# A change to a kernel

A Trainium2 kernel in raw Bass. Each change is traced through the code before it is run; then its result is given, and at the end why.

## The inputs

From the reference program:

~~~python
D_MODEL = 1024
BATCH = 1
SEQ = 512
DEPTH = 1
HEAD_DIM = 64
N_DIFF_HEADS = 4
DIFF_V_DIM = 2 * HEAD_DIM
N_SB_HEADS = 8
DIFF_QK_WIDTH = N_DIFF_HEADS * 2 * HEAD_DIM
DIFF_V_WIDTH = N_DIFF_HEADS * DIFF_V_DIM
SB_WIDTH = N_SB_HEADS * HEAD_DIM
MIX_WIDTH = DIFF_V_WIDTH + SB_WIDTH
QKV_WIDTH = 2 * DIFF_QK_WIDTH + DIFF_V_WIDTH + 3 * SB_WIDTH
QKV_SPLITS = (DIFF_QK_WIDTH, 2 * DIFF_QK_WIDTH, 2 * DIFF_QK_WIDTH + DIFF_V_WIDTH,
              2 * DIFF_QK_WIDTH + DIFF_V_WIDTH + SB_WIDTH,
              2 * DIFF_QK_WIDTH + DIFF_V_WIDTH + 2 * SB_WIDTH)
D_FF = 2816
CONV_WIDTH = 3
N_BUCKETS = 32
MAX_DISTANCE = 128
Q_BLOCK = 128
RMS_EPS = 1e-6
MIX_WIDTH_2 = D_MODEL
NSA_HEADS = MIX_WIDTH_2 // 2 // HEAD_DIM
NSA_KV_HEADS = 2
SWA_HEADS = MIX_WIDTH_2 // 2 // HEAD_DIM
SWA_KV_HEADS = 2
CMP_BLOCK = 32
CMP_STRIDE = 16
CMP_HIDDEN = 256
SEL_BLOCK = 64
SEL_TOPK = 16
SEL_Q_CHUNK = 64
NSA_WINDOW = 512
SWA_WINDOW = 128
BAND_BLOCK = 128
N_NSA_BRANCHES = 3
def setup_inputs(seed=0):
    out = dict(first_inputs(seed))
    for name, value in second_inputs(seed + 1).items():
        if name != "x":
            out[name + "_2"] = value
    return out
def setup_inputs(seed=0):
    import zlib
    import numpy as np
    out = dict(_drawn_inputs(seed))
    spreads = {}
    factors = {'lambda_q1': 3.721,
     'lambda_k1': 2.7,
     'lambda_q2': 64.0,
     'conv_b': 6.533,
     'cmp_k_pos_2': 27.021,
     'cmp_k_b1_2': 64.0,
     'cmp_v_b1_2': 21.551,
     'swa_sinks_2': 6.992}
    for name, (base, spread) in spreads.items():
        noise = np.random.default_rng([zlib.crc32(name.encode()), seed]).standard_normal(out[name].shape)
        drawn = base * np.exp(spread * noise) if base else spread * noise
        out[name] = jnp.asarray(drawn.astype(out[name].dtype))
    for name, factor in factors.items():
        out[name] = (out[name] * factor).astype(out[name].dtype)
    return out
~~~

## The kernel

This version passes the check below. Parts that the changes do not touch are left out, as marked.

~~~python
from contextlib import ExitStack
import math
import numpy as np
import concourse.bass as bass
from concourse import mybir
F32 = mybir.dt.float32
F32R = mybir.dt.float32r
I32 = mybir.dt.int32
ALU = mybir.AluOpType
ACT = mybir.ActivationFunctionType
AX_X = mybir.AxisListType.X
P = 128
T = 512
TB = T // P
D = 1024
KC = D // P
HD = 64
# ... lines 18 to 20 left out
RING = 6
AHEAD = RING - 1
DEEP = 4
# ... lines 24 to 30 left out
CMP_BLOCK, CMP_STRIDE, CMP_HID = 32, 16, 256
NCMP = (T - CMP_BLOCK) // CMP_STRIDE + 1
# ... lines 33 to 77 left out
    order += [U_MIX + (17 + CMP_AT[name] if name in CMP_AT else MIX_AT[name]) for name in FILL2_TASKS]
    return order + [U_WO2 + j for j in WO_ORDER] + list(range(U_UP3, N_UNITS))
MIX_AT = {n: i for i, n in enumerate(("q0", "q1", "q2", "q3", "ks", "kw", "kc", "vc",
                                      "qb0", "qb1", "qb2", "qb3", "kb"))}
CMP_AT = {f"{n}{t}": 4 * s + t for s, n in enumerate(("cmp_k", "cmp_v")) for t in range(4)}
MIX_FIRST = ["ks", "kw", "q0", "q1"]
FILL2_TASKS = (["kc", "vc", "q2"] + [f"cmp_k{t}" for t in range(4)] + ["q3"]
               + [f"cmp_v{t}" for t in range(4)] + ["kb", "qb0", "qb1", "qb2", "qb3"])
ORDER = unit_order()
def fill2_unit(name):
    return U_FILL2 + FILL2_TASKS.index(name)
def chunk_unit(ci):
    return (4 if ci < 4 else 8) + ci
CHUNK_BANK = [4, 5, 7, 6] + [7 - ci % 2 for ci in range(4, 16)]
EVAC2 = [n for n in MIX_FIRST + FILL2_TASKS if n in MIX_AT]
BANK2 = {"ks": 0, "kw": 1, "q0": 2, "q1": 3, "vc": 7}
NAT_BANK = [4, 5, 7, 2]
TURN_ORDER = [[c if kind == "diff" else 4 + c for kind, c in GROUPS1], [0, 1, 2, 3, 4, 6, 5, 7]]
FILL2 = [4] * 48 + [6] * 4 + [0] + [6] * 4 + [0] + [3] * 8 + [0] + [3] * 8 + [0] + [3] * 8
FILL2 = FILL2 + [(0, 4), 0] + [(0, 4), (3, 0)] * 5 + [(3, 12), (12, 6), 6]
def fill2_steps(name):
    return sum(12 if n in CMP_AT else 24 for n in FILL2_TASKS[:FILL2_TASKS.index(name) + 1])
def filled(table, count):
    total = 0
    for n, f in enumerate(table):
        total += sum(f) if isinstance(f, tuple) else f
        if total >= count:
            return n
    raise AssertionError(count)
FILL1 = ([7] * 8 + [8] * 4) * 2 + [7] * 8 + [6] * 4 + [5] * 4 + [4] * 3
FILL1 = FILL1 + [(0, 4)] * 2 + [(3, 4)] * 4 + [(3, 12), (12, 6)]
def turn_steps(g):
    return 4 * (g + 1) + 3 * max(0, g - 1)
NEXT_LATE = {14: 46, 15: 49}
def bucket_runs():
    exact = N_BUCKETS // 2
    runs = [(b, b, b) for b in range(exact)]
    d = np.arange(exact, T)
    large = exact + (np.log(d.astype(np.float32) / exact) / math.log(MAX_DISTANCE / exact)
                     * (N_BUCKETS - exact)).astype(np.int32)
    large = np.minimum(large, N_BUCKETS - 1)
    for b in range(exact, N_BUCKETS):
        at = d[large == b]
        if len(at):
            runs.append((b, int(at[0]), int(at[-1])))
    return runs
def build(nc, weights, x_t, params, rows, table_t, bias_line, out_t):
    with ExitStack() as top:
        def sem(name):
            return top.enter_context(nc.semaphore(name))
        def sb(name, shape, dtype=F32, ctx=top):
            return ctx.enter_context(nc.sbuf_tensor(name, shape, dtype))
        row = sb("row", [P, N_ROW])
        epsc = sb("epsc", [P, 1])
        rcol = sb("rcol", [P, TB])
        sb("gap0", [P, 8])
        w_hi = sb("w_hi", [P, RING, UNIT], F32R)
        with ExitStack() as scope:
            stage = sb("stage", [P, RING, UNIT], ctx=scope)
# ... lines 137 to 149 stand in the diff
        with ExitStack() as scope:
            Y2 = sb("Y2", [P, KC, T], ctx=scope)
        H_hi = sb("H_hi", [P, KC, T], F32R)
        H_lo = sb("H_lo", [P, KC, T], F32R)
        with ExitStack() as scope:
            A = sb("A", [P, FC, T], ctx=scope)
            A_hi = sb("A_hi", [P, DEEP, T], F32R, scope)
            A_lo = sb("A_lo", [P, DEEP, T], F32R, scope)
            conv = sb("conv", [P, 2, 2, T], ctx=scope)
        with ExitStack() as scope:
            with ExitStack() as inner:
                kp_hi_flat = sb("kp_hi", [P, 2 * T], F32R, inner)
                kp_lo_flat = sb("kp_lo", [P, 2 * T], F32R, inner)
            L1 = sb("L1", [P, 2, T], ctx=scope)
            scratch = sb("scratch", [P, 2 * T], ctx=scope)
            with ExitStack() as inner:
                C = sb("C", [P, 8, T], ctx=inner)
            with ExitStack() as inner:
                K_f = sb("K_f", [P, 2, T], ctx=inner)
                QF = sb("QF", [P, 6, T], ctx=inner)
                B_f = sb("B_f", [P, T], ctx=inner)
                QB = sb("QB", [P, 4, T], ctx=inner)
            with ExitStack() as inner:
                T_hi = sb("T_hi", [P, KC, T], F32R, inner)
            QK = sb("QK", [P, 16, T], ctx=scope)
            V = sb("V", [P, 2, TB, T], ctx=scope)
            O = sb("O", [P, TB, D], ctx=scope)
            with ExitStack() as inner:
                T_lo = sb("T_lo", [P, KC, T], F32R, inner)
            strip = sb("strip", [P, 8, T], ctx=scope)
            L0 = sb("L0", [P, 2, T], ctx=scope)
            ident_r = sb("ident_r", [P, P], F32R, scope)
            mask_r = sb("mask_r", [P, P], F32R, scope)
            cdist = sb("cdist", [P, P], ctx=scope)
            kc2 = sb("kc2", [P, 64], ctx=scope)
            hid = sb("hid", [P, 2, 2, 2 * NCMP], ctx=scope)
        W, WT = sq, tmp
        line = O[0:N_DIFF, 0, 0:LINE]
        kpair = V[:, 1, 0:2, :]
        def as_windows(t):
            return t[:, 0:16 * 2 * NCMP].rearrange("p (j n) -> p j n", j=16)
        kp_hi, kp_lo = as_windows(kp_hi_flat), as_windows(kp_lo_flat)
        kp = as_windows(scratch)
        def LM(m, n):
            return (L0, L1)[m][:, n % 2, :]
        def hidden(s):
            return QF[0:2 * NCMP, 0, s * CMP_HID:(s + 1) * CMP_HID]
        HOME2 = {"ks": K_f[:, 0, :], "kw": K_f[:, 1, :], "kb": B_f[:, :], "kc": QF[:, 0, :], "vc": QF[:, 1, :]}
        for r in range(4):
            HOME2[f"q{r}"], HOME2[f"qb{r}"] = QF[:, 2 + r, :], QB[:, r, :]
        vc4 = QF[:, 0, :]
        def cmp_L(g):
            return L1[:, g, :]
        def cmp_PT(h):
            return scratch[:, bass.ts(h, P)]
        def swa_strip(h):
            home = V[:, 1, h // 2, :]
            return home[:, (h % 2) * 256:(h % 2 + 1) * 256]
        PS = top.enter_context(nc.psum_tensor("PS", [P, 8, T], F32))
        def pc(name, k, n=1):
            a, _ = PARAMS[name]
            return par[:, a + k:a + k + n]
        loaded = [sem(f"loaded{i}") for i in range(RING)]
        hi_done = sem("hi_done")
        lo_done = sem("lo_done")
        unit_done = sem("unit_done")
        x_loaded = [sem(f"x_loaded{i}") for i in range(4)]
# ... lines 217 to 222 stand in the diff
        out_done = sem("out_done")
        block = top.enter_context(nc.Block())
        y_done = [sem(f"y_done{i}") for i in range(3)]
        unit_end = {}
        _ended = 0
        for _u in range(N_UNITS):
            _last = [(U_DN1, 0), (U_DN2, 1), (U_DN3, 2)]
            _of = [i for d, i in _last if d + FC - 2 <= _u < d + FC]
            if _of:
                unit_end[_u] = (y_done[_of[0]], KC)
            else:
                _ended += 1
                unit_end[_u] = (unit_done, _ended)
        def wait_unit(eng, u):
            done, count = unit_end[u]
            eng.wait_ge(done, count)
        norm_summed = sem("norm_summed")
        norm_log = sem("norm_log")
        norm_inverse = sem("norm_inverse")
        STAT = 6
        norms = []
        class Norm:
            def __init__(self, name, at, kind, src, before=None, stay=(), order=range(KC)):
                self.name, self.at, self.src, self.before, self.stay, self.order = name, at, src, before, stay, order
                self.total = rstd[:, :] if before is None else conv[:, 0, 0, :]
                if before is None and at > 1:
                    self.ready = sem(f"{name}_ready")
                self.fold = kind == "fold"
                self.adds = KC - 1 if self.fold else KC - 3 if kind == "final" else KC - 2
                self.banks = (2, 4) if kind == "final" else (STAT, 2)
                self.passed = 1 if self.fold else 2
                for other in norms:
                    self.passed += other.passes
# ... lines 256 to 261 stand in the diff
                    self.done = sem(f"{name}_done")
                else:
                    self.scaled = sem(f"{name}_scaled")
                if kind == "post":
                    self.x_done = sem(f"{name}_x_done")
            def wait_ready(self, eng, k):
                if self.at == 1:
                    eng.wait_ge(x_loaded[k // 2] if k else x0_loaded, 16)
                elif self.before is None:
                    eng.wait_ge(self.ready, k + 1)
                else:
                    eng.wait_ge(self.before.x_done, k + 1)
            def place(self, k):
                return PS[:, k, :] if k in self.stay else self.src[:, k, :]
        n_attn_pre = Norm("attn_pre", 1, "fold", X)
        n_attn_post = Norm("attn_post", 2, "post", QK, stay=(KC - 1,))
        n_ffn_pre = Norm("ffn_pre", 3, "fold", X, n_attn_post)
        n_ffn_post = Norm("ffn_post", 4, "post", Y2, stay=[k for k in range(KC) if k not in MOVED])
        n_ffn1 = Norm("ffn1", 5, "fold", X, n_ffn_post)
        n_mix = Norm("mix", 6, "fold", X)
        n_ffn2 = Norm("ffn2", 7, "fold", X, order=WO_ORDER)
        n_final = Norm("final", 8, "final", X)
        def halves():
            return [slice(0, T // 2), slice(T // 2, T)]
        def act_square(act, n, k, src):
            if k >= 2:
                act.wait_ge(n.added, max(1, k - 2))
            if n.fold or k < KC - 1:
                act.activation(sq[:, k % 2, :], src, ACT.Square).then_inc(n.squared, 1)
            else:
                for cols in halves():
                    act.activation(sq[:, k % 2, cols], src[:, cols], ACT.Square).then_inc(n.squared, 1)
        def dve_add(dve, n, k):
            dve.wait_ge(n.squared, k + 1)
            if k >= 2:
# ... lines 297 to 321 stand in the diff
                act.activation(rstd[:, cols], PS[:, n.banks[half], cols], ACT.Ln, bias=epsc[:, 0:1]).then_inc(norm_log, 1)
                act.wait_ge(norm_log, count)
                act.activation(rstd[:, cols], rstd[:, cols], ACT.Exp, scale=-0.5).then_inc(norm_inverse, 1)
        def act_fold(act, n, k):
            n.wait_ready(act, k)
            c = n.order[k]
            act.activation(H_hi[:, c, :], X[:, c, :], ACT.Copy, scale=pc(n.name, c)).then_inc(n.hi, 1)
        def act_norm(act, n):
            for k in range(KC):
                act_square(act, n, k, X[:, k, :])
            act_inverse(act, n)
        def dve_fold(dve, n, k):
            dve.wait_ge(n.hi, k + 1)
            c = n.order[k]
            dve.scalar_tensor_tensor(out=H_lo[:, c, :], in0=X[:, c, :], scalar=pc(n.name, c),
                                     in1=H_hi[:, c, :].bitcast(F32), op0=ALU.mult,
                                     op1=ALU.subtract).then_inc(n.done, 1)
# ... lines 339 to 344 stand in the diff
            for part in ([range(units - late), range(units - late, units)] if late else [range(units)]):
                pe.wait_ge(lo_done, u0 + part[-1] + 1)
                for k in range(KC):
                    pe.wait_ge(n.hi, k + 1)
                    c = n.order[k]
                    for j in part:
                        for w in (w_hi, w_lo):
                            pe.matmul(PS[:, j, :], w[:, (u0 + j) % RING, bass.ts(c, P)], H_hi[:, c, :],
                                      start=(k == 0 and w is w_hi), stop=False)
            for j in range(units):
                for k in range(KC):
                    if j == 0:
                        pe.wait_ge(n.done, k + 1)
                    c = n.order[k]
                    m = pe.matmul(PS[:, j, :], w_hi[:, (u0 + j) % RING, bass.ts(c, P)], H_lo[:, c, :],
                                  start=False, stop=(k == KC - 1))
                m.then_inc(unit_done, 1)
        def dve_post(dve, n):
            for half, cols in enumerate(halves()):
                dve.wait_ge(norm_inverse, n.passed - 1 + half)
                dve.scalar_tensor_tensor(out=tmp[:, 0, cols], in0=n.place(0)[:, cols], scalar=pc(n.name, 0),
                                         in1=rstd[:, cols], op0=ALU.mult, op1=ALU.mult).then_inc(n.scaled, 1)
                dve.wait_ge(n.scaled, half + 1)
                add = dve.tensor_tensor(X[:, 0, cols], X[:, 0, cols], tmp[:, 0, cols], ALU.add)
            add.then_inc(n.x_done, 1)
            for k in range(1, KC):
                if k >= 2:
                    dve.wait_ge(n.x_done, k - 1)
                dve.scalar_tensor_tensor(out=tmp[:, k % 2, :], in0=n.place(k), scalar=pc(n.name, k),
                                         in1=rstd[:, :], op0=ALU.mult, op1=ALU.mult).then_inc(n.scaled, 1)
                dve.wait_ge(n.scaled, k + 2)
                dve.tensor_tensor(X[:, k, :], X[:, k, :], tmp[:, k % 2, :], ALU.add).then_inc(n.x_done, 1)
        def split_matmul(pe, out, w_slot, w_cols, h_hi, h_lo, first, last, skip=False):
            a, b = w_hi[:, w_slot, w_cols], w_lo[:, w_slot, w_cols]
            pe.matmul(out, a, h_hi, start=first, stop=False, skip_group_check=skip)
            pe.matmul(out, a, h_lo, start=False, stop=False, skip_group_check=skip)
            return pe.matmul(out, b, h_hi, start=False, stop=last, skip_group_check=skip)
        def pe_chunk(pe, slot, bank, hi=H_hi, lo=H_lo):
            for k in range(KC):
                m = split_matmul(pe, PS[:, bank, :], slot, bass.ts(k, P), hi[:, k, :], lo[:, k, :],
                                 k == 0, k == KC - 1)
            m.then_inc(unit_done, 1)
        def pe_token_unit(pe, u, t, banks, width, free=None):
            for tb in range(TB):
                for kk in range(2):
                    k = 2 * t + kk
                    wh = w_hi[:, u % RING, kk * T:kk * T + width]
                    wl = w_lo[:, u % RING, kk * T:kk * T + width]
                    hh, hl = H_hi[:, k, bass.ts(tb, P)], H_lo[:, k, bass.ts(tb, P)]
                    o = PS[:, banks[tb], 0:width]
                    if free and kk == 0 and tb in free:
                        pe.wait_ge(*free[tb])
                    pe.matmul(o, hh, wh, start=(k == 0), stop=False)
                    pe.matmul(o, hh, wl, start=False, stop=False)
                    m = pe.matmul(o, hl, wh, start=False, stop=(k == KC - 1))
            m.then_inc(unit_done, 1)
        def act_hi(act, u):
            if u < N_UNITS:
                slot = u % RING
                act.wait_ge(loaded[slot], 16 * (u // RING + 1))
                act.activation(w_hi[:, slot, :], stage[:, slot, :], ACT.Copy).then_inc(hi_done, 1)
        def act_next(act, u):
            act_hi(act, u + AHEAD)
        def pool_lo(pool, u):
            slot = u % RING
            pool.wait_ge(hi_done, u + 1)
            for half in range(2):
                cols = bass.ts(half, T)
                lo = pool.tensor_tensor(w_lo[:, slot, cols], stage[:, slot, cols], w_hi[:, slot, cols].bitcast(F32),
                                        ALU.subtract)
# ... lines 415 to 425 left out
        def pe_ffn(pe, inst, u_up, u_dn, norm):
# ... lines 427 to 434 left out
            for f in range(FC - 2):
# ... lines 436 to 438 left out
                for at, m in enumerate(FIRST_ORDER if f == 0 else range(KC)):
                    if f == 0 and at in (2, 4, 6):
                        pe.wait_ge(zs, z0 + 2 * FC - 6 + at)
                    mm = split_matmul(pe, PS[:, m, :], slot, bass.ts(m, P), A_hi[:, f % DEEP, :], A_lo[:, f % DEEP, :],
                                      f == 0, False)
                mm.then_inc(unit_done, 1)
            pe.wait_ge(lo_done, u_dn + FC)
            for m in LAST_ORDER[inst]:
                for f in (FC - 2, FC - 1):
                    if m == LAST_ORDER[inst][0]:
                        pe.wait_ge(a_lo_done, inst * FC + f + 1)
                    mm = split_matmul(pe, PS[:, m, :], (u_dn + f) % RING, bass.ts(m, P), A_hi[:, f % DEEP, :],
                                      A_lo[:, f % DEEP, :], False, f == FC - 1)
                mm.then_inc(y_done[inst], 1)
        def act_ffn(act, inst, u_up, u_dn, convolved):
            g0 = inst * FC
            def split(f):
# ... lines 456 to 458 left out
                act.activation(A_hi[:, f % DEEP, :], A[:, f, :], ACT.Copy).then_inc(a_hi_done, 1)
# ... lines 460 to 492 left out
        def dve_strip(dve, h):
            dve.wait_ge(const_done, 16)
            dve.tensor_scalar(strip[:, h, :], L0[:, 1, :], slope(h), None, ALU.mult).then_inc(strips_done[1], 1)
        def dve_ffn(dve, inst, u_up, u_dn, convolved):
# ... lines 497 to 503 left out
            def split(f):
                dve.wait_ge(a_hi_done, g0 + f + 1)
                dve.tensor_tensor(A_lo[:, f % DEEP, :], A[:, f, :], A_hi[:, f % DEEP, :].bitcast(F32),
                                  ALU.subtract).then_inc(a_lo_done, 1)
            for n in range(FC):
# ... lines 509 to 518 left out
                for j in range(2):
                    dve.tensor_tensor(z[j], PS[:, pair_bank(n) + j, :], rstd[:, :], ALU.mult).then_inc(zs, 1)
# ... lines 521 to 605 left out
        for items in (items1, items2):
            pre, at = 0, 0
            for n, it in enumerate(items):
# ... lines 609 to 611 left out
                it.bank = [(it.map0 + m) % 3 for m in range(len(it.maps))]
# ... lines 613 to 632 left out
        T_PS, PV_PS = 3, 5
# ... lines 634 to 644 left out
        def dve_chunk(dve, ci):
# ... lines 646 to 648 left out
            dve.scalar_tensor_tensor(out=chunk1(ci), in0=PS[:, CHUNK_BANK[ci], :], scalar=1.0 if ci % 2 else SCALE,
                                     in1=rstd[:, :], op0=ALU.mult, op1=ALU.mult).then_inc(qk_evac[0], 1)
# ... lines 651 to 656 left out
        def dve_evac2(dve, name):
            u = fill2_unit(name) if name in FILL2_TASKS else U_MIX + MIX_FIRST.index(name)
            wait_unit(dve, u)
            dve.tensor_tensor(HOME2[name], PS[:, BANK2.get(name, 6), :], rstd[:, :], ALU.mult).then_inc(qk_evac[1], 1)
# ... lines 661 to 670 left out
        def pe_attn(pe, a, fill=None, per_item=()):
# ... lines 672 to 675 left out
            for n in range(len(items) + 3):
# ... lines 677 to 683 left out
                if it is not None and (it.kind == "diff" or n % 2 == 0):
# ... lines 685 to 688 left out
                    for cols in pieces(it.nk):
                        last = cols.stop == it.nk
                        for x, m in maps:
                            q, k = x.maps[m]
                            mm = pe.matmul(PS[:, x.bank[m], cols], q, k[:, cols], start=True,
                                           stop=(not last or x.kind != "sb"))
                            if last and (x.kind == "soft" or m == 1):
                                mm.then_inc(a.qk_done, 1)
                    if it.kind == "sb":
                        for x, m in maps:
                            pe.matmul(PS[:, x.bank[0], x.nk - P:x.nk], ident_r[:, :], mask_r[:, :],
                                      start=False, stop=True).then_inc(a.qk_done, 1)
                run_fill(early)
                if 2 <= n < len(items) + 2:
# ... lines 703 to 706 left out
                    for kb in range(it.nk // P):
                        mm = pe.transpose(PS[:, T_PS + it.n % 2, bass.ts(kb, P)], W[:, it.n % 2, bass.ts(kb, P)], ident[:, :])
                    mm.then_inc(a.turned, 1)
                run_fill(late)
                if n >= 3:
# ... lines 712 to 715 left out
                    for kb in range(it.nk // P):
                        mm = pe.matmul(PS[:, PV_PS, 0:it.dv], WT[:, it.n % 2, bass.ts(kb, P)], it.v[kb],
                                       start=(kb == 0), stop=(kb == it.nk // P - 1))
                    mm.then_inc(a.pv_done, 1)
                for what in a.hooks["pe"].get(n, []):
                    what(pe)
        def act_attn(act, a, link, after):
            items = a.items
            for n in range(len(items) + 2):
                for what in a.hooks["act0"].get(n, []):
                    what(act)
                if n < len(items) and items[n].kind == "sb":
# ... lines 728 to 734 left out
                    c = link(act.activation(z, PS[:, it.bank[0], 0:it.nk], ACT.Abs))
# ... lines 736 to 757 left out
                if n >= 2:
# ... lines 759 to 762 left out
                    act.activation(WT[:, it.n % 2, 0:it.nk], PS[:, T_PS + it.n % 2, 0:it.nk], ACT.Copy).then_inc(a.wt_ready, 1)
                for what in a.hooks["act"].get(n, []):
                    what(act)
        def dve_attn(dve, a, link, after):
            items = a.items
            for n in range(len(items) + 4):
# ... lines 769 to 782 left out
                if n < len(items):
# ... lines 784 to 790 left out
                    S = PS[:, it.bank[0], 0:it.nk]
                    if it.kind == "sb":
# ... lines 793 to 798 left out
                        dve.tensor_tensor(z, S, z, ALU.subtract).then_inc(a.s_read, 1)
                    else:
                        for m in range(len(it.maps)):
                            dve.tensor_tensor_reduce(
                                out=LM(m, n)[:, 0:it.nk], in0=PS[:, it.bank[m], 0:it.nk], in1=it.bias,
# ... lines 804 to 836 left out
        def pe_turn1(pe, b, g):
            k, bank = TURN_ORDER[b][g], 7
# ... lines 839 to 848 left out
            for i in range(TB):
                mm = pe.transpose(PS[:, bank, bass.ts(i, P)], O[:, i, bass.ts(k, P)], ident[:, :])
                if i == TB - 1:
                    mm.then_inc(o_turned[b], 1)
# ... lines 853 to 856 left out
        def act_turn1(act, b, g):
            act.wait_ge(o_turned[b], g + 1)
            act.activation(turned(b, g)[0], PS[:, 7, :], ACT.Copy).then_inc(o_hi[b], 1)
        def dve_turn1(dve, b, g):
            hi, lo = turned(b, g)
            dve.wait_ge(o_hi[b], g + 1)
            dve.tensor_tensor(lo, PS[:, 7, :], hi.bitcast(F32), ALU.subtract).then_inc(o_split[b], 1)
        def pe_wo1(pe, b, at, groups):
            u, j = (U_WO, U_WO2)[b] + at, WO_ORDER[at]
            for g in groups:
                hi, lo = turned(b, g)
                pe.wait_ge(o_split[b], g + 1)
                cols = bass.ts(TURN_ORDER[b][g], P)
                for x, (w, h) in enumerate(((w_hi, hi), (w_hi, lo), (w_lo, hi))):
                    mm = pe.matmul(PS[:, j, :], w[:, u % RING, cols], h, start=(g == 0 and x == 0),
                                   stop=(g == 7 and x == 2))
                    if g == 7 and x == 2:
                        mm.then_inc(unit_done, 1)
                    yield
        def pe_chunk_steps(pe, u, bank):
            pe.wait_ge(lo_done, u + 1)
            for k in range(KC):
                for x, (w, h) in enumerate(((w_hi, H_hi), (w_hi, H_lo), (w_lo, H_hi))):
                    mm = pe.matmul(PS[:, bank, :], w[:, u % RING, bass.ts(k, P)], h[:, k, :],
                                   start=(k == 0 and x == 0), stop=(k == KC - 1 and x == 2))
                    if k == KC - 1 and x == 2:
                        mm.then_inc(unit_done, 1)
# ... lines 884 to 902 left out
        def pe_mlp(pe, name):
# ... lines 904 to 913 left out
            for j4 in range(4):
                j, cols = 4 * t + j4, slice(j4 * CMP_HID, (j4 + 1) * CMP_HID)
                pe.matmul(o, kp_hi[:, j, :], w_hi[:, u % RING, cols], start=(j == 0), stop=False)
                yield
                pe.matmul(o, kp_hi[:, j, :], w_lo[:, u % RING, cols], start=False, stop=False)
                yield
                mm = pe.matmul(o, kp_lo[:, j, :], w_hi[:, u % RING, cols], start=False, stop=(j == 15))
                if j4 == 3:
                    mm.then_inc(unit_done, 1)
# ... lines 923 to 961 left out
        def head_group(p):
            heads = 1 if GROUPS1[p][0] == "diff" else 2
            k = TURN_ORDER[0][p]
            cols = O[:, :, bass.ts(k, P)]
            done = groups1[p + 1] if p < 7 else len(items1)
            return cols, heads, done
        def pool_head_square(p):
            def what(pool):
                cols, _, done = head_group(p)
                pool.wait_ge(at1.o_done, done)
                z = scratch[:, 0:T].rearrange("p (i d) -> p i d", i=TB)
                pool.tensor_tensor(z, cols, cols, ALU.mult).then_inc(head_sq, 1)
            return what
        def pool_head_scale(p):
            def what(pool):
                cols, heads, _ = head_group(p)
                pool.wait_ge(head_root, p + 1)
                if heads == 1:
                    x = cols
# ... lines 981 to 987 left out
                else:
                    x = cols.rearrange("p i (h d) -> p i h d", h=2)
# ... lines 990 to 1031 left out
        def pe_rcol(pe, n):
            pe.wait_ge(norm_inverse, n.passed)
            for tb in range(TB):
                mm = pe.transpose(PS[:, STAT, bass.ts(tb, P)], rstd[:, bass.ts(tb, P)], ident[:, :])
            mm.then_inc(rcol_turned, 1)
        def dve_rcol(dve, b):
            dve.wait_ge(rcol_turned, b + 1)
            dve.tensor_copy(rcol[:, :], PS[:, STAT, :].rearrange("p (b c) -> p b c", b=TB)[:, :, 0]).then_inc(rcol_done, 1)
# ... lines 1040 to 1059 left out
        def act_windows(s):
            def what(act):
                act.wait_ge(cm["kp"], s + 1)
                act.activation(kp_hi, kp, ACT.Copy).then_inc(cm["kp_hi"], 1)
            return what
        def pool_windows_lo(s):
            def what(pool):
                pool.wait_ge(cm["kp_hi"], s + 1)
                pool.tensor_tensor(kp_lo, kp, kp_hi.bitcast(F32), ALU.subtract).then_inc(cm["kp_lo"], 1)
            return what
        def act_hidden(s):
            def what(act):
                act.wait_ge(cm["raw"], 64)
                wait_unit(act, fill2_unit(("cmp_k3", "cmp_v3")[s]))
                act.activation(hidden(s), PS[0:2 * NCMP, 7, 0:CMP_HID], ACT.Copy).then_inc(cm["mlp"], 1)
            return what
        def pe_hidden(pe):
            pe.wait_ge(cm["mlp"], 2)
            for s in range(2):
                for half in range(2):
                    at = s * CMP_HID + half * P
                    mm = pe.transpose(PS[:, 7, at:at + 2 * NCMP], hidden(s)[:, bass.ts(half, P)],
                                      ident[0:2 * NCMP, 0:2 * NCMP])
            mm.then_inc(cm["pre_t"], 1)
# ... lines 1084 to 1091 left out
        def pe_second(pe):
# ... lines 1093 to 1097 left out
            for i in range(4):
                for g in range(2):
                    for half in range(2):
                        mm = pe.matmul(PS[32 * i:32 * i + NCMP, 7, g * HD:(g + 1) * HD],
                                       hid[:, 1, half, g * NCMP:(g + 1) * NCMP], pc("w2_v", half * HD, HD),
                                       start=(half == 0), stop=(half == 1))
            mm.then_inc(cm["kv"], 1)
# ... lines 1105 to 1108 left out
        def act_second(act):
            act.wait_ge(cm["kv"], 1)
            act.wait_ge(cm["none"], 2)
            for g in range(2):
                rows = slice(g * HD, (g + 1) * HD)
                act.activation(kc2[rows, g * 32:g * 32 + NCMP], PS[rows, 7, P:P + NCMP], ACT.Copy).then_inc(cm["kv_sb"], 1)
            for i in range(4):
                rows = slice(32 * i, 32 * i + NCMP)
                act.activation(vc4.rearrange("p (g i d) -> p g i d", g=2, i=TB)[rows, :, i, :],
                               PS[rows, 7, 0:2 * HD].rearrange("p (g d) -> p g d", g=2), ACT.Copy).then_inc(cm["kv_sb"], 1)
        def pe_cmp_s(half):
            def what(pe):
# ... lines 1121 to 1123 left out
                for r in (2 * half, 2 * half + 1):
                    for i in range(TB):
                        mm = pe.matmul(PS[:, 7, bass.ts(4 * (r % 2) + i, 64)], QF[:, 2 + r, bass.ts(i, P)], kc2[:, :],
                                       start=True, stop=True)
                mm.then_inc(cm["s"], 1)
# ... lines 1129 to 1148 left out
        def dve_cmp_shift(g):
            def what(dve):
# ... lines 1151 to 1158 left out
                dve.tensor_tensor(cmp_logits(g), cmp_logits(g), mx.unsqueeze(2).to_broadcast([P, 16, NCMP]),
                                  ALU.subtract).then_inc(cm["l"], 1)
# ... lines 1161 to 1189 left out
        def pe_cmp_turn(g):
            def what(pe):
# ... lines 1192 to 1195 left out
                for r in range(4):
                    mm = pe.transpose(PS[:, 7, bass.ts(r, P)], cmp_L(g)[:, bass.ts(r, P)], ident[:, :])
                mm.then_inc(cm["t"], 1)
            return what
        def act_cmp_turn(g):
            def what(act):
                act.wait_ge(cm["t"], g + 1)
                act.activation(scratch[:, bass.ts(g, T)], PS[:, 7, :], ACT.Copy).then_inc(cm["pt"], 1)
            return what
        def pe_cmp_pv(pair):
            def what(pe):
# ... lines 1207 to 1209 left out
                for h in (2 * pair, 2 * pair + 1):
                    mm = pe.matmul(PS[:, 7, bass.ts(h % 2, 256)], cmp_PT(h), vc4[:, bass.ts(h // 4, 256)], start=True, stop=True)
                mm.then_inc(cm["pv"], 1)
# ... lines 1213 to 1235 left out
        hook(at2, "act", at + 1, act_gelu)
        hook(at2, "dve0", at + 2, dve_blank_values)
        hook(at2, "pe", at + 3, pe_second)
        hook(at2, "act", at + 4, act_second)
        for half in range(2):
            hook(at2, "dve", at + 3 + half, dve_cmp_blank(half))
            hook(at2, "pe", at + 5 + 3 * half, pe_cmp_s(half))
            hook(at2, "dve", at + 6 + 3 * half, dve_cmp_logits(half))
        for g in range(2):
            hook(at2, "dve", at + 10 + 2 * g, dve_cmp_shift(g))
            hook(at2, "act", at + 11 + 2 * g, act_cmp_exp(g))
            hook(at2, "dve", at + 14 + 2 * g, dve_cmp_probs(g))
            hook(at2, "dve", at + 15 + 2 * g, dve_cmp_weigh(g))
            hook(at2, "pe", at + 17 + 2 * g, pe_cmp_turn(g))
            hook(at2, "act", at + 18 + 2 * g, act_cmp_turn(g))
        for pair in range(4):
            hook(at2, "pe", at + 21 + 2 * pair, pe_cmp_pv(pair))
            hook(at2, "dve", at + 22 + 2 * pair, dve_cmp_add(pair))
        for g in range(6):
            at = filled(FILL2, fill2_steps("qb3") + turn_steps(g)) + 1
            hook(at2, "act0", at, lambda act, g=g: act_turn1(act, 1, g))
            hook(at2, "dve0", at, lambda dve, g=g: dve_turn1(dve, 1, g))
        @block.sync
        def _(sp):
            def load(u0, u1):
                for u in range(u0, u1):
                    if u >= RING:
                        wait_unit(sp, u - RING)
                    sp.dma_start(stage[:, u % RING, :], weights[ORDER[u]]).then_inc(loaded[u % RING], 16)
            first = weights[ORDER[0]]
            sp.dma_start(stage[:, 0, 0:T], first[:, 0:T]).then_inc(w0_loaded, 16)
            sp.dma_start(stage[:, 0, T:UNIT], first[:, T:UNIT]).then_inc(loaded[0], 16)
            sp.dma_start(X[:, 1, :], x_t[:, 1, :]).then_inc(x_loaded[0], 16)
            load(1, 2)
            for pair in range(1, 4):
                sp.dma_start(X[:, 2 * pair:2 * pair + 2, :], x_t[:, 2 * pair:2 * pair + 2, :]).then_inc(x_loaded[pair], 16)
                if pair < 3:
                    load(pair + 1, pair + 2)
            sp.dma_start(par[:, KC:], params[:, KC:]).then_inc(par_loaded, 16)
            sp.dma_start(tab[:, :], table_t).then_inc(tab_loaded, 16)
            sp.dma_start(row[:, :], rows.to_broadcast([P, N_ROW])).then_inc(row_loaded, 16)
            load(4, fill2_unit("kc") + RING)
            sp.wait_ge(qk_evac[1], EVAC2.index("kc") + 1)
            for s in range(2):
                if s == 1:
                    load(fill2_unit("kc") + RING, fill2_unit("vc") + RING + 1)
                    sp.wait_ge(cm["kp"], 1)
                    sp.wait_ge(qk_evac[1], EVAC2.index("vc") + 1)
                for g in range(2):
                    src = QF[g * HD:(g + 1) * HD, s, :]
                    sp.dma_start(kpair[0:HD, g, :], src).then_inc(cm["raw"], 16)
                    sp.dma_start(kpair[HD:P, g, 0:T - 1], src[:, 1:T]).then_inc(cm["raw"], 16)
            load(fill2_unit("vc") + RING + 1, N_UNITS)
            for k in range(KC):
                sp.wait_ge(n_final.scaled, k + 1)
                sp.dma_start(out_t[:, k, :], Y2[:, k, :]).then_inc(out_done, 16)
            sp.wait_ge(out_done, 16 * KC)
        @block.gpsimd
        def _(pool):
# ... lines 1295 to 1304 stand in the diff
            pool.affine_select(out=strip[:, N_DIFF, 0:P], in_=strip[:, N_DIFF, 0:P], compare_op=ALU.is_gt, fill=MASKED,
                               base=0, pattern=[[-1, P]], channel_multiplier=1).then_inc(const_done, 1)
            pool.wait_ge(const_done, 6)
            pool.tensor_copy(ident_r[:, :], ident[:, :]).then_inc(const_done, 1)
            pool.tensor_copy(mask_r[:, :], strip[:, N_DIFF, 0:P]).then_inc(const_done, 1)
            pool.wait_ge(w0_hi, 1)
            pool.tensor_tensor(w_lo[:, 0, 0:T], stage[:, 0, 0:T], w_hi[:, 0, 0:T].bitcast(F32),
                               ALU.subtract).then_inc(w0_lo, 1)
            pool.wait_ge(hi_done, 1)
            pool.tensor_tensor(w_lo[:, 0, T:UNIT], stage[:, 0, T:UNIT], w_hi[:, 0, T:UNIT].bitcast(F32),
                               ALU.subtract).then_inc(lo_done, 1)
            run(1, 2)
            for u in range(2, 5):
                pool.wait_ge(n_attn_pre.done, 2 * u)
                run(u, u + 1)
            run(5, chunk_unit(4) + AHEAD)
            pool_attn(pool, at1)
            run(U_WO + AHEAD, U_UP2 + 12)
            pool.wait_ge(n_ffn1.done, KC)
            di, ci = L0[:, 0, :].bitcast(I32), tmp[:, 0, 0:P].bitcast(I32)
            dist, cd = L0[:, 1, :], cdist[:, :]
            pool.iota(di, pattern=[[-1, T]], base=3 * P, channel_multiplier=1).then_inc(const_done, 1)
            pool.iota(ci.rearrange("p (i c) -> p i c", i=4),
                      pattern=[[P, 4], [-CMP_STRIDE, 32]], base=-(CMP_BLOCK - 1), channel_multiplier=1).then_inc(const_done, 1)
            pool.wait_ge(const_done, 10)
            pool.tensor_copy(dist, di).then_inc(const_done, 1)
            pool.tensor_copy(cd, ci).then_inc(const_done, 1)
            pool.wait_ge(const_done, 12)
            pool.affine_select(out=WT[:, 1, 0:256], in_=dist[:, 256:512], compare_op=ALU.is_ge, fill=FAR,
                               base=P, pattern=[[-1, 256]], channel_multiplier=1).then_inc(const_done, 1)
            pool.wait_ge(const_done, 13)
            pool.affine_select(out=WT[:, 1, 0:256], in_=WT[:, 1, 0:256], compare_op=ALU.is_gt, fill=FAR,
                               base=0, pattern=[[1, 256]], channel_multiplier=-1).then_inc(const_done, 1)
            pool.affine_select(out=dist, in_=dist, compare_op=ALU.is_ge, fill=FAR,
                               base=3 * P, pattern=[[-1, T]], channel_multiplier=1).then_inc(const_done, 1)
            pool.affine_select(out=cd.rearrange("p (i c) -> p i c", i=4),
                               in_=cd.rearrange("p (i c) -> p i c", i=4), compare_op=ALU.is_ge, fill=FAR,
                               base=-(CMP_BLOCK - 1), pattern=[[P, 4], [-CMP_STRIDE, 32]], channel_multiplier=1).then_inc(const_done, 1)
            run(U_UP2 + 12, U_NAT + 3 + AHEAD)
            pool_attn(pool, at2)
            run(U_WO2 + AHEAD, N_UNITS)
        @block.scalar
        def _(act):
            count = [0]
            def link(ins):
                ins.then_inc(act_self, 1)
                count[0] += 1
                return count[0]
            def after(c):
                act.wait_ge(act_self, c)
            act.dma_start(X[:, 0, :], x_t[:, 0, :]).then_inc(x0_loaded, 16)
            act.dma_start(par[:, 0:KC], params[:, 0:KC]).then_inc(gain_loaded, 16)
            act.wait_ge(w0_loaded, 16)
            act.activation(w_hi[:, 0, 0:T], stage[:, 0, 0:T], ACT.Copy).then_inc(w0_hi, 1)
            act.wait_ge(gain_loaded, 16)
            act_fold(act, n_attn_pre, 0)
            act.wait_ge(loaded[0], 16)
            act.activation(w_hi[:, 0, T:UNIT], stage[:, 0, T:UNIT], ACT.Copy).then_inc(hi_done, 1)
            act_fold(act, n_attn_pre, 1)
# ... lines 1364 to 1380 left out
            for ci in range(4):
# ... lines 1382 to 1385 left out
                if ci == 1:
                    act.wait_ge(rcol_done, 1)
                    for tb in range(TB):
                        act.activation(V[:, 1, tb, :], PS[:, tb, :], ACT.Copy,
# ... lines 1390 to 1405 left out
            for at, j in enumerate(WO_ORDER):
                wait_unit(act, U_WO + at)
                act_square(act, n_attn_post, at, PS[:, j, :])
                if at < KC - 1:
                    act.activation(QK[:, j, :], PS[:, j, :], ACT.Copy).then_inc(n_attn_post.ready, 1)
# ... lines 1411 to 1420 left out
            for k, m in enumerate(LAST_ORDER[0]):
                act.wait_ge(y_done[0], k + 1)
                act_square(act, n_ffn_post, k, PS[:, m, :])
                if m in MOVED:
                    act.activation(Y2[:, m, :], PS[:, m, :], ACT.Copy).then_inc(y_moved, 1)
# ... lines 1426 to 1448 left out
            for tb in (3, 0, 1, 2):
                act.activation(V[:, 0, tb, 0:NAT2], PS[:, NAT_BANK[tb], 0:NAT2], ACT.Copy,
# ... lines 1451 to 1471 left out
        def _(pe):
            pe.wait_ge(const_done, 1)
# ... lines 1474 to 1503 left out
            pe.wait_ge(const_done, 8)
# ... lines 1505 to 1543 left out
        def _(dve):
# ... lines 1545 to 1581 left out
            after(link(dve.tensor_tensor(small[:, 0:1], small[:, 5:6], small[:, 4:5], ALU.subtract)))
            after(link(dve.tensor_scalar(small[:, 0:1], small[:, 0:1], LAM_INIT, None, ALU.subtract)))
            dve.wait_ge(const_done, 8)
# ... lines 1585 to 1588 left out
            for k in range(1, n_attn_post.adds + 1):
# ... lines 1590 to 1595 left out
            for k in range(1, n_ffn_post.adds + 1):
# ... lines 1597 to 1633 left out
            for k in range(KC):
                residual(2, n_final, k)
                if 2 <= k <= n_final.adds + 1:
                    dve_add(dve, n_final, k - 1)
            for half, cols in enumerate(halves()):
                dve.wait_ge(norm_inverse, n_final.passed - 1 + half)
                first = dve.scalar_tensor_tensor(out=Y2[:, 0, cols], in0=X[:, 0, cols], scalar=pc("final", 0),
                                                 in1=rstd[:, cols], op0=ALU.mult, op1=ALU.mult)
            first.then_inc(n_final.scaled, 1)
            for k in range(1, KC):
                dve.scalar_tensor_tensor(out=Y2[:, k, :], in0=X[:, k, :], scalar=pc("final", k),
                                         in1=rstd[:, :], op0=ALU.mult, op1=ALU.mult).then_inc(n_final.scaled, 1)
def kernel(**inp):
# ... lines 1647 to 1652 left out
    def by_token(w):
        wide = np.zeros((D, T), f32)
        wide[:, :w.shape[1]] = w
        return wide.reshape(4, 2, P, T).transpose(0, 2, 1, 3).reshape(4, P, UNIT)
    def up(w):
        w = w.reshape(D, 2, FC, P).transpose(0, 2, 1, 3).reshape(D, 2 * FF)
        return chunks(w)
    def pairs(w):
        return w.reshape(D, 2, 4, HD).transpose(0, 2, 1, 3).reshape(D, 8 * HD)
# ... lines 1662 to 1665 left out
    qk = np.stack([a.reshape(D, 4, P) for a in (dq, dk, sq_, sk)], axis=2).reshape(D, 16 * P)
# ... lines 1667 to 1681 left out
    def cols(v):
        return np.asarray(v).reshape(-1, P).T
    params = np.concatenate(
        [cols(inp[n]) for n in ("attn_pre_norm", "attn_post_norm", "ffn_pre_norm", "ffn_post_norm",
# ... lines 1686 to 1704 left out
    return np.ascontiguousarray(out.transpose(2, 1, 0).reshape(1, T, D))
~~~

## The check

Each version is built for the chip and then run in the instruction-level simulator with its race detector on. The run must end, and the outputs must be finite and agree with the reference within bounds. A version can fail by a data race, a semaphore race, a deadlock, NaN or inf, wrong values, a read of memory that it has not written, or a refusal by the build. The simulator fills memory that was never written with NaN and refuses most reads of bytes that still belong to an earlier tile.

## Change 1, to the kernel above

~~~diff
--- before.py
+++ after.py
@@ -137,13 +137,15 @@
         w_lo = sb("w_lo", [P, RING, UNIT], F32R)
         X = sb("X", [P, KC, T])
         par = sb("par", [P, N_PARAMS])
-        ones = sb("ones", [P, P])
+        ones = sb("ones", [P, P], F32R)
         ident = sb("ident", [P, P])
         stat = sb("stat", [P, 4, 8])
         small = sb("small", [P, 64])
         tab = sb("tab", [N_DIFF, N_BUCKETS])
         gates = sb("gates", [P, TB, 3 * N_NSA])
         sb("gap1", [P, 8])
+        with ExitStack() as scope:
+            sq_parts = sb("sq_parts", [P, 2, T], F32R, scope)
         sq = sb("sq", [P, 2, T])
         rstd = sb("rstd", [P, T])
         tmp = sb("tmp", [P, 2, T])
@@ -217,6 +219,7 @@
         x0_loaded, w0_loaded, w0_hi, w0_lo, gain_loaded = map(sem, ("x0_loaded", "w0_loaded", "w0_hi", "w0_lo", "gain_loaded"))
         par_loaded, row_loaded, tab_loaded = map(sem, ("par_loaded", "row_loaded", "tab_loaded"))
         const_done = sem("const_done")
+        ones_filled = sem("ones_filled")
         dve_self = sem("dve_self")
         act_self = sem("act_self")
         line_out = sem("line_out")
@@ -256,6 +259,7 @@
                 self.passes = 1 if self.fold else 2
                 norms.append(self)
                 self.squared = sem(f"{name}_squared")
+                self.total_hi, self.total_lo = sem(f"{name}_total_hi"), sem(f"{name}_total_lo")
                 self.added = sem(f"{name}_added")
                 if kind == "fold":
                     self.hi = sem(f"{name}_hi")
@@ -297,25 +301,38 @@
                 dve.wait_ge(n.added, k - 1)
             dve.tensor_tensor(n.total, sq[:, 0, :] if k == 1 else n.total, sq[:, k % 2, :],
                               ALU.add).then_inc(n.added, 1)
+        def total_part(part):
+            return sq_parts[:, part, :]
+        def act_total(act, n):
+            act.wait_ge(n.added, n.adds)
+            act.activation(total_part(0), n.total, ACT.Copy).then_inc(n.total_hi, 1)
+        def dve_total(dve, n):
+            dve.wait_ge(n.total_hi, 1)
+            dve.tensor_tensor(total_part(1), n.total, total_part(0).bitcast(F32), ALU.subtract).then_inc(n.total_lo, 1)
         def pe_stat(pe, n):
+            if n.fold:
+                pe.wait_ge(n.total_lo, 1)
+                for part in range(2):
+                    mm = pe.matmul(PS[:, STAT, :], ones[:, :], total_part(part), start=(part == 0), stop=(part == 1))
+                mm.then_inc(norm_summed, 1)
+                return
             pe.wait_ge(n.added, n.adds)
-            if n.fold:
-                pe.matmul(PS[:, STAT, :], ones[:, :], n.total, start=True, stop=True).then_inc(norm_summed, 1)
-                return
             for bank, cols in zip(n.banks, halves()):
-                pe.matmul(PS[:, bank, cols], ones[:, :], n.total[:, cols], start=True, stop=False)
+                pe.matmul(PS[:, bank, cols], ones[:, :].bitcast(F32), n.total[:, cols], start=True, stop=False)
             for k in range(n.adds + 1, KC - 1):
                 pe.wait_ge(n.squared, k + 1)
                 for bank, cols in zip(n.banks, halves()):
-                    pe.matmul(PS[:, bank, cols], ones[:, :], sq[:, k % 2, cols], start=False, stop=False)
+                    pe.matmul(PS[:, bank, cols], ones[:, :].bitcast(F32), sq[:, k % 2, cols], start=False, stop=False)
             for half, (bank, cols) in enumerate(zip(n.banks, halves())):
                 pe.wait_ge(n.squared, KC + half)
-                pe.matmul(PS[:, bank, cols], ones[:, :], sq[:, (KC - 1) % 2, cols], start=False,
+                pe.matmul(PS[:, bank, cols], ones[:, :].bitcast(F32), sq[:, (KC - 1) % 2, cols], start=False,
                           stop=True).then_inc(norm_summed, 1)
         def pe_warm(pe, count):
             for _ in range(count):
-                pe.matmul(PS[:, 0, 0:P], ones[:, :], ones[:, :], start=True, stop=True)
+                pe.matmul(PS[:, 0, 0:P], ones[:, :].bitcast(F32), ones[:, :].bitcast(F32), start=True, stop=True)
         def act_inverse(act, n):
+            if n.fold:
+                act_total(act, n)
             for half, cols in enumerate([slice(0, T)] if n.fold else halves()):
                 count = n.passed - n.passes + half + 1
                 act.wait_ge(norm_summed, count)
@@ -339,6 +356,7 @@
         def dve_norm(dve, n, wait=True):
             for k in range(1, n.adds + 1):
                 dve_add(dve, n, k)
+            dve_total(dve, n)
             if wait:
                 dve.wait_ge(norm_inverse, n.passed)
         def pe_first(pe, n, u0, units, late=0):
@@ -1295,10 +1313,13 @@
             def run(u0, u1):
                 for u in range(u0, u1):
                     pool_lo(pool, u)
-            pool.memset(ones[:, :], 1.0 / D).then_inc(const_done, 1)
-            pool.memset(ident[:, :], 0.0).then_inc(const_done, 1)
+            pool.memset(ident[:, :], 1.0 / D).then_inc(ones_filled, 1)
+            pool.wait_ge(ones_filled, 1)
+            pool.tensor_copy(ones[:, :], ident[:, :]).then_inc(const_done, 1)
             pool.memset(epsc[:, :], EPS).then_inc(const_done, 1)
             pool.memset(strip[:, N_DIFF, 0:P], 0.0).then_inc(const_done, 1)
+            pool.wait_ge(const_done, 1)
+            pool.memset(ident[:, :], 0.0).then_inc(const_done, 1)
             pool.wait_ge(const_done, 4)
             pool.affine_select(out=ident[:, :], in_=ident[:, :], compare_op=ALU.not_equal, fill=1.0, base=0,
                                pattern=[[-1, P]], channel_multiplier=1).then_inc(const_done, 1)
~~~

### Trace

1. Hunks in order.
 - Allocation: `ones` becomes F32R at the same size. A new `sq_parts` [P, 2, T] F32R is opened in its own scope just before `sq`.
 - Semaphores: `ones_filled` is new.
 - `Norm`: each norm gets `total_hi` and `total_lo`.
 - Norm helpers: `total_part`, `act_total` and `dve_total` are new. `pe_stat` for folds issues two F32R matmuls into bank STAT (6), waiting on `total_lo`. Other uses of `ones` gain `.bitcast(F32)`. `act_inverse` calls `act_total` for folds.
 - `dve_norm`: calls `dve_total` after the adds.
 - Pool start: `ident` is filled with 1/D, copied to `ones`, then cleared to 0. The `const_done` order changes.

2. Placement. `with ExitStack() as scope: sq_parts = sb("sq_parts", [P, 2, T], F32R, scope)` closes before `sq = sb("sq", [P, 2, T])`. Both take 2·512·4 = 4096 bytes per partition, so the release lets `sq` occupy the same bytes, as `stage` and `w_lo` do (`pool_lo` reads one and writes the other in place). Part 0 is then `sq[:, 0, :]` and part 1 is `sq[:, 1, :]`. Nothing later moves, and space does not grow. The question is therefore about hazards between `sq` and its alias, including `W`, which is `sq`.

3. Are squares still being read when `act_total` overwrites `sq[:, 0]`? For a fold, `self.adds = KC - 1`, which is 7. The DVE adds run k = 1 to 7: k=1 reads sq slots 0 and 1; k=4 reads slot 0; k=6 reads slot 0 last; k=7 reads slot 1. Each increments `n.added` by 1. `act.wait_ge(n.added, n.adds)` waits for 7, the end of the last add, so both slots have been read and `n.total` is final. ScalarE's own square writes (k=6 to slot 0) were completed through `n.squared`, which DVE waited on before adding. No hazard remains there.

4. Does `dve_total` read complete data? `dve.wait_ge(n.total_hi, 1)` follows the ACT copy, which followed `added` 7. DVE therefore sees its own last add finished, although the Trainium skill warns that the VectorE drain alone does not make a same-engine read-after-write safe. It writes slot 1, whose last reader was add 7, already complete. Input and output are distinct: it reads `n.total` (either `rstd` or `conv[:, 0, 0, :]`) and part 0, and writes part 1. All three are SBUF operands starting at partition 0, so the different-quadrant hang of the VectorE page does not arise.

5. Does PE get both parts? `pe.wait_ge(n.total_lo, 1)` is reached only after `total_hi`, so part 0 is complete as well. Matmul part 0 has start=True, stop=False; part 1 has start=False, stop=True. This is one accumulation group in bank 6. Only the second matmul increments `norm_summed`, so the count remains one per fold, agreeing with `passes = 1`. The skill says matmuls complete in program order, so one increment on the last is enough. `pe_rcol` also uses bank 6, but only after `norm_inverse`.

6. Who overwrites the parts or the total next? `act_inverse` waits on `norm_summed` before Ln writes `rstd`. By then DVE has finished reading `rstd` (its `total_lo` released PE), and PE has finished reading both parts. Later squares are issued by ScalarE after that wait, and `act_square` for the next norm is on the same engine. For totals in `conv`, the printed FFN evacuation reads `rstd` after inversion, so its work belongs behind `norm_inverse`. The printed Pool work uses `tmp`, `L0` and `cdist`, not `sq`. The attention writers of `W` lie in left-out lines; their inputs are products already scaled by the inverse, for example `dve_chunk` using `rstd`, which places them after it.

7. Is there a circular wait? The chain is ACT squares, DVE adds, ACT copy (`total_hi`), DVE subtract (`total_lo`), PE matmuls (`norm_summed`), ACT Ln and Exp. `act_norm` issues all eight squares before `act_inverse`. `act_square` k=7 needs `added` 5, and DVE reaches all seven adds before it blocks on `total_hi`. PE waits behind neither ACT's copy nor DVE's subtract in a reversed way. Calling `dve_norm` with `wait=False` still runs `dve_total`. Whether every fold uses `dve_norm` is in left-out lines around 1545 to 1633; a fold adding by hand would leave `total_lo` at 0. The printed manual loops belong to `n_attn_post`, `n_ffn_post` and `n_final`, which take the non-fold branch and need no `total_lo`.

8. Pool constants. Old increments were ones 1, ident 2, epsc 3, strip 4. New ones are ones copy 1, epsc 2, strip 3, ident clear 4. `pool.wait_ge(ones_filled, 1)` orders fill before copy. `pool.wait_ge(const_done, 1)` orders copy before the clear. Could the epsc or strip increment satisfy that wait before the copy completes? All come from Pool; the skill gives strict FIFO per Q7, and an instruction completes only when all eight cores are done. Epsc completing on every core implies the copy did on every core. The first increment is therefore the copy's. The same reasoning covers `pe.wait_ge(const_done, 1)`, which now means `ones` is rounded and ready.

9. The remaining counts: `pool.wait_ge(const_done, 4)` now covers the clear and strip, before the affine selects bring it to 6, the F32R copies to 8, and later stages to 10, 12, 13 and 16. Totals are unchanged. Epsc and strip each become available one count earlier than before, so an old threshold for them still suffices. `ident` is usable only after its affine select, and printed waits for the finished constants use 8.

10. Operand legality. `ones` is produced as F32R by `tensor_copy`, as `ident_r` is. Part 0 is an ACT Copy to F32R, like `H_hi`; part 1 is a DVE result to F32R, like `H_lo`. Both operands of the new matmul are F32R, and N is 512, one bank. The other matmuls pair `ones[:, :].bitcast(F32)` with F32 data, including both operands of `pe_warm`. The types match everywhere.

11. Values. 1/1024 is a power of two, so rounding leaves it exact. High part plus residual reproduces the total closely, and the products are accumulated in fp32 PSUM. The high part cannot be lost, since start=True is only on the first. No meaningful error enters `rstd`.

12. Semaphores grow by 2·8 + 1 = 17. The full total cannot be formed from the printed names. `total_hi` and `total_lo` are per norm with one increment each, so no other increment can meet their waits.

13. Weighing: no printed line yields a fault. The riskiest new access is the overwrite of `sq` through `sq_parts`, closed before by `act.wait_ge(n.added, n.adds)` and after by the `norm_summed` wait. The remaining doubt is a hidden fold that skips `dve_norm`, which would hang. The forecast is a pass.

Verdict before the run: it passes the check (chance of passing: 85 in 100).

### Result

The version passed the check.

## Why change 1 passed

A near version failed with a data race:

~~~text
RaceCondition: Single-core race (core 0)
WRITE(rstd) without proper synchronization with prior op READ(rstd) which is Pool instruction #6, but this WRITE is only synchronized with Pool instructions through #4.
Prior Instruction I-612 :  PL TensorCopy wait:S[ones_filled]>=1 out=[dt.float32r@ones_set:[[128, 128], [1, 128]]] in=[dt.float32@rstd_set:[[512, 128], [1, 128]]]  update:S[const_done]++1
Current Instruction I-12756 : DVE TensorTensor wait:S[attn_pre_squared]>=2 out=[dt.float32@rstd_set:[[512, 128], [1, 512]]] in=[dt.float32@sq_set:[[1024, 128], [1, 512]], dt.float32@sq_set+512:[[1024, 128], [1, 512]]] op=AluOpType.add  update:S[attn_pre_added]++1
~~~

From that version to this one:

~~~diff
--- before.py
+++ after.py
@@ -1314,10 +1314,11 @@
                 for u in range(u0, u1):
                     pool_lo(pool, u)
-            pool.memset(rstd[:, 0:P], 1.0 / D).then_inc(ones_filled, 1)
+            pool.memset(ident[:, :], 1.0 / D).then_inc(ones_filled, 1)
             pool.wait_ge(ones_filled, 1)
-            pool.tensor_copy(ones[:, :], rstd[:, 0:P]).then_inc(const_done, 1)
-            pool.memset(ident[:, :], 0.0).then_inc(const_done, 1)
+            pool.tensor_copy(ones[:, :], ident[:, :]).then_inc(const_done, 1)
             pool.memset(epsc[:, :], EPS).then_inc(const_done, 1)
             pool.memset(strip[:, N_DIFF, 0:P], 0.0).then_inc(const_done, 1)
+            pool.wait_ge(const_done, 1)
+            pool.memset(ident[:, :], 0.0).then_inc(const_done, 1)
             pool.wait_ge(const_done, 4)
             pool.affine_select(out=ident[:, :], in_=ident[:, :], compare_op=ALU.not_equal, fill=1.0, base=0,
~~~

The weak place is the Pool start-up, where `ones` is now made by a `tensor_copy` from a scratch buffer holding 1/D. The scratch must not be overwritten before that copy has read it.

Here the scratch is `ident`. Its next writer is the clearing memset on the same engine, issued behind `pool.wait_ge(const_done, 1)`. The increments that can meet that wait are Pool's own: the copy, then the `epsc` and `strip` memsets. The Trainium skill says each Q7 takes its queue in order and that an instruction completes when all eight cores have. So a first count means the copy has finished.

The near version used `rstd[:, 0:P]`. Its message names the pair: I-612, Pool's TensorCopy reading `rstd`, and I-12756, the DVE add of `attn_pre` writing it. That add writes `n.total`, which is `rstd[:, :]` when `before` is None, and waits on `attn_pre_squared` only; the message says this reaches Pool through #4, while the copy is #6. The rule is the message's: a write must be ordered after the prior read.

Moving the scratch to `ident` takes Pool off `rstd`, and the added wait guards the clear. Removing that wait alone was not run.

On a chip. No chip run of this version is shown, and a pass in the simulator leaves that open.

The trace in hindsight. The forecast was right. Step 8 decided it: "copy 1, epsc 2, strip 3, ident clear 4" recounts correctly, and it tests whether another increment could meet the wait before the copy. Step 9's thresholds 6, 8, 10, 12, 13 and 16 also recount, as do the 17 semaphores of step 12.

Step 13 ranks the `sq_parts` overlay as riskiest, while the near failure lay in the scratch fill, which only step 8 covers. Step 6 on `conv` and on the writers of `W`, and step 7 on folds that might skip `dve_norm`, rested on left-out lines. The pass settles these for the simulator: the run ended and no race was reported.

To carry over. When a constant is staged through a borrowed buffer at start-up, check that the buffer's next writer, on any engine, waits for the copy that reads it.
